# A change to a kernel

A Trainium2 kernel in raw Bass. Each change is traced through the code before it is run; then its result is given, and at the end why.

## The inputs

From the reference program:

~~~python
D_MODEL = 1024
BATCH = 1
SEQ = 1024
DEPTH = 1
D_FF = 2816
CONV_WIDTH = 1024
CONV_HEADS = 16
CONV_K = 3
SSM_WIDTH = 512
SSM_GROUP = 16
SSM_GROUPS = SSM_WIDTH // SSM_GROUP
SSM_STATE = 64
DT_MIN = 0.001
DT_MAX = 0.1
N_MOD = 9
EPS = 1e-6
IN_COLS = 3 * CONV_WIDTH + SSM_WIDTH + 2 * D_MODEL
kernel_name = "hybrid_shortconv_s5_macaron_block"
_drawn_inputs = setup_inputs
def setup_inputs(seed: int = 0) -> dict:
    key = jax.random.key(seed)
    ks = jax.random.split(key, 32)
    L, D, G, P, H = DEPTH, D_MODEL, SSM_GROUPS, SSM_STATE, SSM_GROUP
    nrm = lambda k, shape, s: jax.random.normal(k, shape, jnp.float32) * s
    gain = lambda k: 1.0 + 0.02 * jax.random.normal(k, (L, D), jnp.float32)
    a_im_base = jnp.pi * jnp.arange(P, dtype=jnp.float32)
    return {
        "x": nrm(ks[0], (BATCH, SEQ, D), 1.0),
        "c": nrm(ks[1], (BATCH, D), 1.0),
        "w_ada": nrm(ks[2], (L, D, N_MOD * D), 0.5 * D ** -0.5),
        "b_ada": nrm(ks[3], (L, N_MOD * D), 0.01),
        "g_ffn1": gain(ks[4]),
        "w1_a": nrm(ks[5], (L, D, D_FF), D ** -0.5),
        "w3_a": nrm(ks[6], (L, D, D_FF), D ** -0.5),
        "w2_a": nrm(ks[7], (L, D_FF, D), D_FF ** -0.5),
        "g_mix": gain(ks[8]),
        "w_in": nrm(ks[9], (L, D, IN_COLS), D ** -0.5),
        "conv_w": nrm(ks[10], (L, CONV_K, CONV_WIDTH), CONV_K ** -0.5),
        "w_conv_out": nrm(ks[11], (L, CONV_WIDTH, D), CONV_WIDTH ** -0.5),
        "a_re": -0.5 + nrm(ks[12], (L, G, P), 0.01),
        "a_im": a_im_base + nrm(ks[13], (L, G, P), 0.01),
        "b_re": nrm(ks[14], (L, G, P, H), (2.0 * H) ** -0.5),
        "b_im": nrm(ks[15], (L, G, P, H), (2.0 * H) ** -0.5),
        "c_re": nrm(ks[16], (L, G, H, P), P ** -0.5),
        "c_im": nrm(ks[17], (L, G, H, P), P ** -0.5),
        "log_dt": jax.random.uniform(ks[18], (L, G), jnp.float32,
                                     math.log(DT_MIN), math.log(DT_MAX)),
        "d_skip": nrm(ks[19], (L, SSM_WIDTH), 1.0),
        "w_glu": nrm(ks[20], (L, SSM_WIDTH, SSM_WIDTH), SSM_WIDTH ** -0.5),
        "w_ssm_out": nrm(ks[21], (L, SSM_WIDTH, D), SSM_WIDTH ** -0.5),
        "w_out": nrm(ks[22], (L, D, D), D ** -0.5),
        "g_ffn2": gain(ks[23]),
        "w1_b": nrm(ks[24], (L, D, D_FF), D ** -0.5),
        "w3_b": nrm(ks[25], (L, D, D_FF), D ** -0.5),
        "w2_b": nrm(ks[26], (L, D_FF, D), D_FF ** -0.5),
        "g_final": 1.0 + 0.02 * jax.random.normal(ks[27], (D,), jnp.float32),
    }
def setup_inputs(seed=0):
    import zlib
    import numpy as np
    out = dict(_drawn_inputs(seed))
    spreads = {}
    factors = {'b_ada': 5.455,
     'g_ffn1': 8.0,
     'g_mix': 8.0,
     'a_re': 64.0,
     'a_im': 64.0,
     'b_re': 64.0,
     'b_im': 64.0,
     'c_re': 64.0,
     'c_im': 64.0,
     'log_dt': 64.0,
     'w_glu': 25.608,
     'g_ffn2': 64.0,
     'g_final': 9.717,
     'd_skip': 8.0,
     'w_ssm_out': 7.726}
    for name, (base, spread) in spreads.items():
        noise = np.random.default_rng([zlib.crc32(name.encode()), seed]).standard_normal(out[name].shape)
        drawn = base * np.exp(spread * noise) if base else spread * noise
        out[name] = __import__('jax').numpy.asarray(drawn.astype(out[name].dtype))
    for name, factor in factors.items():
        out[name] = (out[name] * factor).astype(out[name].dtype)
    return out
~~~

## The kernel

This version passes the check below. Parts that the changes do not touch are left out, as marked.

~~~python
from contextlib import ExitStack
import concourse.bass as bass
from concourse import mybir
F32 = mybir.dt.float32
F32R = mybir.dt.float32r
ACT = mybir.ActivationFunctionType
ALU = mybir.AluOpType
P = 128
D = 1024
T = 1024
KD = D // P
HALF = T // 2
J = 8
C = T // J
FF = 2816
FT = FF // P
FIRST_MOD = ((0, 2), (2, KD))
CHUNKS = ((0, 8), (8, 8), (16, 6))
G, H, NS = 32, 16, 64
KP = G // 2
NT = G * H // P
LEVELS = 7
PAD = C // 2
NMOD = 9 * KD
EPS = 1e-6
PI = 3.141592653589793
ROUND = 12582912.0
TWO_PI = (6.28125, 0.0019350051879882812, 3.0199159819104966e-07)
A_, B_, C_, D_ = range(4)
def phases():
    out = [("setup", 0, (2, 1, 4, 4), 0, 2 * KD)]
    def ffn(name, ada):
        for n, (_, count) in enumerate(CHUNKS):
            c = count if ada and n < 2 else 0
            out.append((f"{name}.up{n}", 2 * count, (count, count, c, 0), count, 0))
            out.append((f"{name}.down{n}", KD, (0, 0, 4, 4), 0, 0))
# ... lines 37 to 51 left out
    def __init__(self, slab, unit, g, h):
        self.slab, self.unit, self.g, self.h = slab, unit, g, h
def starts():
    at, slab, unit, g, h = {}, 0, [0, 0, 0, 0], 0, 0
    for name, slabs, units, gs, hs in phases():
        at[name] = At(slab, tuple(unit), g, h)
        slab, g, h = slab + slabs, g + gs, h + hs
        unit = [a + b for a, b in zip(unit, units)]
    return at
ACC = {n: 2 * n + 2 * (KD - 1) * (n - 1) for n in (1, 2, 3)}
def column(ap, m):
    return ap.rearrange("p (m o) -> p m o", o=1)[:, m, :]
def by_act(j):
    return j % 3 == 1
class Steps:
    def __init__(self, engine, semaphore):
        self.engine, self.semaphore, self.base, self.k = engine, semaphore, 0, 0
    def then(self, instruction):
        instruction.then_inc(self.semaphore, 1)
        self.k += 1
        self.engine.wait_ge(self.semaphore, self.base + self.k)
    def enter(self, i, each):
        self.start = self.base + self.k
        self.base, self.k, self.each = self.start + i * each, 0, each
    def leave(self, turns):
        assert self.k == self.each, (self.k, self.each)
        self.base, self.k = self.start + turns * self.each, 0
def block_kernel(nc, a, out):
    at = starts()
    with ExitStack() as ctx:
        base = (nc.sbuf_base + 31) // 32 * 32
        top = [base]
        def region(nbytes):
            at_ = top[0]
            top[0] += nbytes
            return at_
        KB = 1024
        rX, rH, rM, rA = region(32 * KB), region(64 * KB), region(64 * KB), region(16 * KB)
        rRaw, rW, rS = region(16 * KB), region(16 * KB), region(8 * KB)
        def sb(name, shape, offset, dt=F32):
            return nc.alloc_sbuf_tensor_at(name, shape, dt, offset=offset)
# ... lines 93 to 119 left out
        toep = sb("toep", [P, 8, P], rX + 8704)
        sc_a = sb("sc_a", [P, 4, 2, PAD + C], rX + 12800)
        sc_b = sb("sc_b", [P, 4, 2, PAD + C], rX + 18944)
        u_chunk = sb("u_chunk", [P, 8, C], rX + 25088)
        ba = sb("ba", [P, 4, 2, J, H], rA)
# ... lines 125 to 135 left out
        def small(name, shape, dt=F32):
            size = 4
            for n in shape[1:]:
                size *= n
            return sb(name, shape, region((size + 31) // 32 * 32), dt)
# ... lines 141 to 163 left out
        B_ADA, GN, CW, DS, GF = 8, (80, 88, 96), 104, P, P + NT
        SH, SC, GT = (0, 24, 48), (8, 32, 56), (16, 40, 64)
        unit = [ctx.enter_context(nc.psum_tensor(f"unit_{x}", [P, T], F32)) for x in "abcd"]
        x_kept = nc.dram_tensor("x_kept", (P, KD * T), F32).ap()
        u_kept = nc.dram_tensor("u_kept", (NT, P, T), F32).ap()
        y_kept = nc.dram_tensor("y_kept", (NT, P, T), F32).ap()
        sg_kept = nc.dram_tensor("sg_kept", (16, P, T), F32).ap()
        def sem(name):
            return ctx.enter_context(nc.semaphore(name))
# ... lines 173 to 178 left out
        unit_free = [sem(f"unit_free_{x}") for x in "abcd"]
# ... lines 180 to 182 left out
        ada_more = sem("ada_more")
        ada_summed = sem("ada_summed")
# ... lines 185 to 190 left out
        sq_done = sem("sq_done")
        sq_used = sem("sq_used")
        acc_done = sem("acc_done")
        stat_full = sem("stat_full")
# ... lines 195 to 213 left out
        scan_step = sem("scan_step")
        scan_done = sem("scan_done")
        sg_saved = [sem("sg_saved0"), sem("sg_saved1")]
        sg_loaded = [sem("sg_loaded0"), sem("sg_loaded1")]
        y_saved = sem("y_saved")
        y_loaded = sem("y_loaded")
        s_sum = sem("s_sum")
        s_split = sem("s_split")
        s_ready = sem("s_ready")
        gated = sem("gated")
        merged_done = sem("merged_done")
        x_back = sem("x_back")
        y_gained = sem("y_gained")
        out_full = sem("out_full")
        rms_ready = sem("rms_ready")
        o_final_act = sem("o_final_act")
        o_final_dve = sem("o_final_dve")
        stored = sem("stored")
        act_step = sem("act_step")
        dve_step = sem("dve_step")
        block = ctx.enter_context(nc.Block())
        @block.sync
        def _(sp):
            def row(dst, src, first):
                n = src.shape[0]
                sp.dma_start(dst[first:first + n, :], src).then_inc(rows_loaded, 16)
            def tiles(ap):
                return ap.rearrange("(m p) -> m p", p=P)
            row(v_rows, tiles(a["c"][0]), 0)
            row(v_rows, tiles(a["b_ada"][0]), B_ADA)
            for n, name in enumerate(("g_ffn1", "g_mix", "g_ffn2")):
                row(v_rows, tiles(a[name][0]), GN[n])
            row(v_rows, a["conv_w"][0].rearrange("k (m p) -> (k m) p", p=P), CW)
            row(e_rows, tiles(a["d_skip"][0]), 0)
            row(e_rows, tiles(a["g_final"]), NT)
            x_tok = a["x"][0].rearrange("(c j) n -> c j n", j=J)
            for j in range(J):
                sp.dma_start(x_rows[:, j, :], x_tok[:, j, :]).then_inc(x_loaded[j], 16)
            ada = a["w_ada"][0].rearrange("(k p) n -> p k n", p=P)
            for k in range(KD):
                if k == KD - 2:
                    for r, w in enumerate((a["w1_a"][0], a["w3_a"][0])):
                        sp.dma_start(raw[:, r, :, :], w.rearrange("(k p) (f n) -> p k f n", p=P, n=P)[:, :, 0, :]).then_inc(
                            slab_loaded[r], 16)
                sp.dma_start(ada_first[:, k, :], ada[:, k, 0:16 * P]).then_inc(ada_loaded[k], 16)
            def load(s, r, src, tiles_k=KD):
                if not (isinstance(s, int) and s < 4):
                    sp.wait_ge(slab_split, 2 * (s - 3))
                sp.dma_start(raw[:, r, 0:tiles_k, :], src).then_inc(slab_loaded[r], 16)
            def ffn(name, w1, w3, w2, with_ada):
                v1 = w1.rearrange("(k p) (f n) -> p k f n", p=P, n=P)
                v3 = w3.rearrange("(k p) (f n) -> p k f n", p=P, n=P)
                v2 = w2.rearrange("(k p) (m n) -> p k m n", p=P, n=P)
                for n, (f0, count) in enumerate(CHUNKS):
                    here = at[f"{name}.up{n}"].slab
                    many = (4, 3, 0)[n] if with_ada else 0
                    def up(i, e0=0):
                        for e in range(e0, 2):
                            load(here + 4 * i + 2 * e, 2 * e, v1[:, :, f0 + 2 * i + e, :])
                            load(here + 4 * i + 2 * e + 1, 2 * e + 1, v3[:, :, f0 + 2 * i + e, :])
                        if many:
                            first, turn0 = ((16, 0), (48, 8))[n]
                            cols = ada[:, :, first * P:(first + many * count) * P].rearrange(
                                "p k (i m) -> p k i m", m=many * P)
                            for e in range(2):
                                sp.wait_ge(ada_summed, turn0 + 1 + 2 * i + e)
                                sp.dma_start(ada_raw[:, :, 0:many * P], cols[:, :, 2 * i + e, :]).then_inc(ada_more, 16)
                    up(0, 1 if with_ada and n == 0 else 0)
                    with sp.Fori(1, count // 2) as i:
                        up(i)
                    here2 = at[f"{name}.down{n}"].slab
                    with sp.Fori(0, KD // 4) as i:
                        for r in range(4):
                            load(here2 + 4 * i + r, r, v2[:, f0:f0 + count, 4 * i + r, :], count)
            ffn("ffn1", a["w1_a"][0], a["w3_a"][0], a["w2_a"][0], True)
            w_in = a["w_in"][0].rearrange("(k p) (m n) -> p k m n", p=P, n=P)
            def load_parameters():
                def as_states(ap):
                    return ap.rearrange("(k g) p -> (g p) k", g=2)
                with nc.allow_non_contiguous_dma(reason="small parameter tables"):
                    sp.dma_start(lam[:, 0, :], as_states(a["a_re"][0])).then_inc(lam_loaded, 16)
                    sp.dma_start(lam[:, 1, :], as_states(a["a_im"][0])).then_inc(lam_loaded, 16)
                    for g2 in range(2):
                        per = a["log_dt"][0].rearrange("(k g) -> g k", g=2)[g2:g2 + 1, :]
                        sp.dma_start(dt_[NS * g2:NS * g2 + NS, :], per.to_broadcast([NS, KP])).then_inc(lam_loaded, 16)
                    for part, b in enumerate(("b_re", "b_im")):
                        sp.dma_start(b_in[:, part, :, :], a[b][0].rearrange("(k g) p h -> (g p) k h", g=2)).then_inc(b_loaded, 16)
            for r in range(NT):
                if r == 2:
                    sp.wait_ge(x_final, 2 * KD)
                    load_parameters()
                    sp.dma_start(x_kept, x_res[:, :, :].rearrange("p k t -> p (k t)")).then_inc(x_kept_done, 16)
                load(at["u"].slab + r, r, w_in[:, :, 24 + r, :])
            for first, where in ((36, 0), (28, 8)):
                with sp.Fori(0, 2) as i:
                    for r in range(4):
                        load(at["gates"].slab + where + 4 * i + r, r, w_in[:, :, first + 4 * i + r, :])
            def conv_in(name, m0):
                n = 0
                for m in range(m0, m0 + 4):
                    for col in (8, 16, 0):
                        load(at[name].slab + n, n % 4, w_in[:, :, col + m, :])
                        n += 1
            conv_in("conv_in0", 0)
            glu = a["w_glu"][0].rearrange("(k p) (m n) -> p k m n", p=P, n=P)
            for r in range(NT):
                load(at["glu"].slab + r, r, glu[:, :, r, :], NT)
            conv_in("conv_in1", 4)
            w_so = a["w_ssm_out"][0].rearrange("(k p) (m n) -> p k m n", p=P, n=2 * P)
            for r in range(4):
                sp.wait_ge(slab_split, 2 * (at["ssm_out"].slab + r - 3))
                sp.dma_start(raw[:, r, :, :].rearrange("p (k e) n -> p k (e n)", e=2),
                             w_so[:, :, r, :]).then_inc(slab_loaded[r], 16)
            for name, w in (("conv_out", a["w_conv_out"][0]), ("w_out", a["w_out"][0])):
                v = w.rearrange("(k p) (m n) -> p k m n", p=P, n=P)
                with sp.Fori(0, 2) as i:
                    for r in range(4):
                        load(at[name].slab + 4 * i + r, r, v[:, :, 4 * i + r, :])
            ffn("ffn2", a["w1_b"][0], a["w3_b"][0], a["w2_b"][0], False)
            out_tok = out[0].rearrange("(c j) n -> c j n", j=J)
            for j in range(J):
                if by_act(j):
                    sp.wait_ge(o_final_act, sum(by_act(n) for n in range(j + 1)))
                else:
                    sp.wait_ge(o_final_dve, sum(not by_act(n) for n in range(j + 1)))
                sp.dma_start(out_tok[:, j, :], o_out[:, j, :]).then_inc(stored, 16)
            sp.wait_ge(stored, 16 * J)
        @block.gpsimd
        def _(pool):
# ... lines 343 to 349 left out
            def split(i, first):
                for r in range(4):
                    pool.wait_ge(slab_loaded[r], 16 * (i + 1))
                    for part in range(2):
                        rows = slice(part * KD // 2, (part + 1) * KD // 2)
                        if not first or r >= 2:
                            pool.wait_ge((slab_half, slab_used)[part], 4 * i + r - 1)
                        high = w_high[:, r % 2, rows, :]
                        pool.tensor_tensor(high, raw[:, r, rows, :], one, ALU.mult).then_inc(high_split, 1)
                        pool.wait_ge(high_split, 2 * (4 * i + r) + part + 1)
                        pool.tensor_tensor(w_low[:, r % 2, rows, :], raw[:, r, rows, :], high.bitcast(F32),
                                           ALU.subtract).then_inc(slab_split, 1)
# ... lines 362 to 365 left out
        def _(pe):
            def take(u, uses):
                if not (isinstance(uses, int) and uses == 0):
                    pe.wait_ge(unit_free[u], uses)
            def product(u, slot, high, low, kts, ready=None, row=None, s=None):
# ... lines 371 to 386 left out
            def all_used(s, last):
                last.then_inc(slab_used, 1)
                pe.wait_ge(slab_used, s + 1)
                pe.sem_inc(slab_half, 1)
            def slab(s, slot, u, uses, high, low, kts, ready=None):
                pe.wait_ge(slab_split, 2 * s + 1)
                take(u, uses)
                last = product(u, slot, high, low, kts, ready=ready, s=s)
                if kts > KD // 2:
                    last.then_inc(slab_used, 1)
                else:
                    all_used(s, last)
            pe.wait_ge(consts, 4)
            pe.wait_ge(rows_loaded, 8 * 16)
            pe.transpose(unit[A_][:, 0:P], v_rows[:, :], ident[:, :])
            pe.transpose(unit[A_][:, P:P + NT + KD], e_rows[:, :], ident[0:NT + KD, 0:NT + KD]).then_inc(setup_full, 1)
            for j in range(J):
                pe.wait_ge(x_loaded[j], 16)
# ... lines 405 to 409 left out
            def ada_tiles(w, count, u):
                for t in range(count):
                    last = pe.matmul(unit[u][:, t:t + 1], w[:, t * P:(t + 1) * P], ones[:, 0:1], start=True, stop=True)
                last.then_inc(ada_full, 1)
            take(A_, 1)
            for half in range(2):
                for m in range(KD):
                    pe.wait_ge(sq_done, KD * half + m + 1)
                    pe.matmul(unit[A_][:, HALF * half:HALF * half + HALF], ones[:, :], sq[:, m, :], start=(m == 0),
                              stop=(m == KD - 1)).then_inc(sq_used, 1)
            def statistics(n, half):
                t = slice(HALF * half, HALF * half + HALF)
                pe.wait_ge(acc_done, ACC[n] + 2 * (KD - 2) + half + 1)
                pe.matmul(unit[C_][:, t], ones[:, :], s1[:, t], start=True, stop=False)
                pe.wait_ge(sq_done, 2 * KD * n + 2 * (KD - 1) + 2 * half)
                pe.matmul(unit[C_][:, t], ones[:, :], s0[:, t], start=False, stop=True).then_inc(stat_full, 1)
# ... lines 426 to 432 left out
            def first_pair(s, uses, h0, between):
                pe.wait_ge(slab_split, 2 * s + 3)
                for u in (A_, B_):
                    take(u, uses[u])
                for half in range(2):
                    t = slice(HALF * half, HALF * half + HALF)
                    for k in range(KD):
# ... lines 440 to 442 left out
                        if half == 0 and k == KD // 2:
                            pe.wait_ge(slab_split, 2 * s + 4)
                        for u in (A_, B_):
                            wh, wl = w_high[:, u, k, :], w_low[:, u, k, :]
                            for part, (w, x) in enumerate(((wh, h_high), (wh, h_low), (wl, h_high))):
# ... lines 448 to 453 left out
            def up(name, n, i, with_ada):
                here = at[f"{name}.up{n}"]
                if isinstance(i, int):
                    first_pair(here.slab, here.unit, here.h - 2 * KD,
                               (lambda: None) if name == "ffn1" else (lambda: statistics(2, 1)))
                else:
                    slab(here.slab + 2 * i, 0, A_, here.unit[A_] + i, h_high, h_low, KD)
                if with_ada and n < 2:
                    pe.wait_ge(ada_summed, 8 * n + i + 2)
                    take(C_, here.unit[C_] + i)
                    ada_tiles(ada_sum, 4 - n, C_)
                if not isinstance(i, int):
                    slab(here.slab + 2 * i + 1, 1, B_, here.unit[B_] + i, h_high, h_low, KD)
            def down(name, kts, i):
                here = at[name]
                for e in range(2):
                    slab(here.slab + 2 * i + e, e, C_ + e, here.unit[C_ + e] + i, g_high, g_low, kts,
                         (g_ready, here.g - kts))
# ... lines 472 to 492 left out
            def downs(name, kts, n):
                with pe.Fori(0, KD // 2 if n is None else KD // 2 - 1) as i:
                    down(name, kts, i)
                if n is not None:
                    last_pair(name, kts, n)
            ends = at["end"]
            def back(m, i, e):
                pe.wait_ge(y_gained, m + 1)
                take(e, ends.unit[e] + i)
                for j in range(J):
                    last = pe.transpose(unit[e][:, j * P:(j + 1) * P], y_gain[:, e, j * P:(j + 1) * P], ident[:, :])
                last.then_inc(out_full, 1)
            def last_down(i, count):
                here = at["ffn2.down2"]
                for e in range(2):
                    slab(here.slab + 2 * i + e, e, C_ + e, here.unit[C_ + e] + i, g_high, g_low, count,
                         (g_ready, here.g - count))
                    if e == 1:
                        back(2 * i, i, 0)
                    elif not isinstance(i, int):
                        back(2 * i - 1, i - 1, 1)
            def ffn(name, with_ada):
# ... lines 515 to 528 left out
            def turn_c():
                pe.wait_ge(c_loaded, 16 * 2)
                take(D_, here.unit[D_])
                for part in range(2):
                    for k in range(KP):
                        col = (part * KP + k) * H
                        last = pe.transpose(unit[D_][:, col:col + H], c_rows[:, part, k, :], ident[0:H, 0:H])
                last.then_inc(ssm_full, 1)
                statistics(1, 1)
# ... lines 538 to 541 left out
            def gates(t):
                def gate_slab(q_):
                    slab(here.slab + 4 * t + q_, q_ % 2, q_ % 2, here.unit[q_ % 2] + 2 * t + q_ // 2, h_high, h_low, KD)
# ... lines 545 to 578 left out
                for g2 in range(2):
                    rows = slice(NS * g2, NS * g2 + NS)
                    for kk in range(4):
                        dst = unit[D_][:, (4 * g2 + kk) * P:(4 * g2 + kk + 1) * P]
                        pe.matmul(dst, toep[:, 4 * g2 + kk, :], u_chunk[:, 2 * kk + g2, :], start=True, stop=False)
                        for part in range(2):
                            last = pe.matmul(dst, ca[rows, kk, part, 1:9, :].rearrange("p d h -> p (d h)"),
                                             sc_b[rows, kk, part, PAD:], start=False, stop=(part == 1))
                last.then_inc(ssm_full, 1)
                gate_slab(3)
            with pe.Fori(0, NT) as t:
                gates(t)
            def conv_in(name):
                here = at[name]
                with pe.Fori(0, 2) as i:
                    for e in range(2):
                        for n, u in enumerate((A_, B_, C_)):
                            slab(here.slab + 6 * i + 3 * e + n, (3 * e + n) % 2, u, here.unit[u] + 2 * i + e,
                                 h_high, h_low, KD)
# ... lines 598 to 626 left out
        def _(act):
# ... lines 628 to 630 left out
            def square(m, half, added):
                t = slice(HALF * half, HALF * half + HALF)
                act.wait_ge(acc_done, added)
                act.activation(s0[:, t], x_res[:, m, t], ACT.Square).then_inc(sq_done, 1)
            def square_end(n, e, half):
                act.wait_ge(x_final, 2 * KD * (n - 1) + 2 * (KD - 2) + 2 * half + e + 1)
                square(KD - 2 + e, half, ACC[n] + 2 * (KD - 2) + (half - 1 if e == 0 else half + 1))
            def load_sqrt():
                return act.activation(table[:, :], eps[:, :], ACT.Sqrt)
            for half in range(2):
# ... lines 641 to 649 left out
                for m in range(KD):
                    if half == 1:
                        act.wait_ge(sq_used, m + 1)
                    act.activation(sq[:, m, :], x_res[:, m, t], ACT.Square).then_inc(sq_done, 1)
            def norm(n, h0):
                def root(half):
                    t = slice(HALF * half, HALF * half + HALF)
                    if n == 0:
                        act.wait_ge(sq_used, KD * (half + 1))
                    else:
                        act.wait_ge(stat_full, 2 * (n - 1) + half + 1)
                    act.activation(s0[:, t], unit[C_ if n else A_][:, t], ACT.Sqrt, bias=eps[:, 0:1],
                                   scale=1.0 / D).then_inc(root_done, 1)
                root(0)
                if n == 0:
                    root(1)
                else:
                    square_end(n, 0, 1)
                for step in range(2 * KD):
                    if n > 0 and step == 2:
                        square_end(n, 1, 1)
                    if n > 0 and step == 6:
                        root(1)
                    half, m = divmod(step, KD)
                    t = slice(HALF * half, HALF * half + HALF)
# ... lines 675 to 683 left out
            def up(name, n):
                here = at[f"{name}.up{n}"]
                with act.Fori(0, CHUNKS[n][1]) as i:
                    act.wait_ge(slab_used, here.slab + 2 * i + 1)
                    act.activation(s0[:, :], unit[A_][:, :], ACT.Silu).then_inc(unit_free[A_], 1)
                    act.wait_ge(unit_free[B_], here.unit[B_] + i + 1)
                    act.activation(g_high[:, i, :], s1[:, :], ACT.Copy).then_inc(g_split, 1)
            def down_squares(n):
                with act.Fori(0, KD - 2) as m:
                    for half in range(2):
                        act.wait_ge(x_final, 2 * KD * (n - 1) + 2 * m + half + 1)
                        square(m, half, ACC[n] + 2 * m + half - 1)
                for e in range(2):
                    square_end(n, e, 0)
# ... lines 698 to 714 left out
            def load_u(t):
                if isinstance(t, int) and t == 0:
                    act.wait_ge(u_kept_done[0], 16)
                else:
                    act.wait_ge(ssm_full, 1 + 4 * t)
                u_src = u_kept.rearrange("t (g h) (j c) -> j t h g c", h=H, j=J)
                for j in range(J):
                    act.dma_start(u_chunk[H * j:H * j + H, :, :], u_src[j][t]).then_inc(u_loaded, 16)
# ... lines 723 to 734 left out
                def gate_slab(q_):
                    act.wait_ge(slab_used, here.slab + 4 * t + q_ + 1)
                    if not first or q_ >= 2:
                        act.wait_ge(sg_saved[q_ % 2], 16 * (2 * t + q_ // 2))
                    act.activation(stage[q_ % 2][:, :], unit[q_ % 2][:, :], ACT.Sigmoid).then_inc(unit_free[q_ % 2], 1)
                    act.wait_ge(unit_free[q_ % 2], here.unit[q_ % 2] + 2 * t + q_ // 2 + 1)
                    act.dma_start(sg_kept.rearrange("(t q) p n -> q t p n", q=4)[q_][t], stage[q_ % 2][:, :]).then_inc(sg_saved[q_ % 2], 16)
# ... lines 742 to 774 left out
            def conv_in(name):
                here = at[name]
                with act.Fori(0, 4) as m:
                    act.wait_ge(slab_used, here.slab + 3 * m + 1)
                    act.wait_ge(unit_free[B_], here.unit[B_] + m)
                    act.activation(s0[:, :], unit[A_][:, :], ACT.Copy).then_inc(unit_free[A_], 1)
            for stage_ in range(2):
                act.wait_ge(sg_saved[stage_], 16 * 8)
# ... lines 783 to 795 left out
            def sg_load(n, e):
                act.dma_start(stage[e][:, :], sg_kept[n]).then_inc(sg_loaded[e], 16)
# ... lines 798 to 812 left out
                def conv_out(i, more):
                    for e in range(2):
                        m = 2 * i + e
                        act.wait_ge(unit_free[e], here.unit[e] + i + 1)
                        if more:
                            sg_load(m + 10, e)
                        act.wait_ge(merged_done, m + 1)
                        act.activation(g_high[:, m, :], merged[:, :], ACT.Copy).then_inc(g_split, 1)
                        act.dma_start(x_res[:, m, :], x_tiles[m]).then_inc(x_back, 16)
                with act.Fori(0, KD // 2 - 1) as i:
                    conv_out(i, True)
                conv_out(KD // 2 - 1, False)
            own.then(load_sqrt())
            down_squares(2)
            norm(2, at["norm2"].h)
            for n in range(3):
                up("ffn2", n)
            here, ends = at["ffn2.down2"], at["end"]
            with act.Fori(0, KD // 2) as i:
                for e in range(2):
                    m = 2 * i + e
                    for half in range(2):
                        act.wait_ge(x_final, 4 * KD + 2 * m + half + 1)
                        square(m, half, ACC[3] + 2 * m + half - 1)
                act.wait_ge(out_full, 2 * i + 1)
                act.activation(o_rows[:, :, :].rearrange("p j (m n) -> p m j n", n=P)[:, 2 * i, :, :],
                               unit[A_][:, :].rearrange("p (j n) -> p j n", n=P), ACT.Copy).then_inc(unit_free[A_], 1)
            act.wait_ge(stat_full, 5)
            act.activation(rms[:, :], unit[C_][:, 0:J], ACT.Sqrt, bias=eps[:, 0:1], scale=1.0 / D).then_inc(root_done, 1)
            act.wait_ge(unit_free[B_], ends.unit[B_] + 4)
            act.wait_ge(rms_ready, 1)
            for j in range(J):
                if by_act(j):
                    act.activation(o_out[:, j, :], o_rows[:, j, :], ACT.Copy, scale=rms[:, j:j + 1]).then_inc(o_final_act, 1)
        @block.vector
        def _(dve):
            own = Steps(dve, dve_step)
            mul, add, sub = ALU.mult, ALU.add, ALU.subtract
            dve.wait_ge(setup_full, 1)
            dve.tensor_copy(vt[:, :], unit[A_][:, 0:P + NT + KD]).then_inc(vt_ready, 1)
            dve.wait_ge(vt_ready, 1)
            dve.sem_inc(unit_free[A_], 1)
            for j in range(0, J, 2):
                dve.wait_ge(setup_full, 2 + j)
                dve.tensor_copy(x_res[:, :, j * C:(j + 1) * C],
                                unit[C_][:, :].rearrange("p (m c) -> p m c", c=C)).then_inc(unit_free[C_], 1)
            def accumulate(half, squared, count):
                t = slice(HALF * half, HALF * half + HALF)
                dve.wait_ge(sq_done, squared + 1)
                dve.tensor_tensor(s1[:, t], s1[:, t], s0[:, t], add).then_inc(acc_done, 1)
                dve.wait_ge(acc_done, count + 1)
            def clear_sums(n):
                for half in range(2):
                    dve.memset(s1[:, HALF * half:HALF * half + HALF], 0.0).then_inc(acc_done, 1)
                dve.wait_ge(acc_done, ACC[n])
            def root(n, half):
                t = slice(HALF * half, HALF * half + HALF)
                dve.wait_ge(root_done, 2 * n + half + 1)
                own.then(dve.reciprocal(rstd[n][:, t], s0[:, t]))
            def ada_columns(dst, src, count, loaded=None):
                for k in range(KD):
                    if loaded is not None:
                        if k == KD - 3:
                            root(0, 0)
                            root(0, 1)
                            dve.sem_inc(unit_free[A_], 1)
                        dve.wait_ge(loaded[k], 16)
                    by = cond[:, k:k + 1]
                    if k == 0:
                        last = dve.tensor_scalar(dst[:, 0:count], src[:, k, 0:count], by, None, mul)
                    else:
                        last = dve.scalar_tensor_tensor(out=dst[:, 0:count], in0=src[:, k, 0:count], scalar=by,
                                                        in1=dst[:, 0:count], op0=mul, op1=add)
                    if k < KD - 1:
                        own.then(last)
                last.then_inc(ada_summed, 1)
            dve.wait_ge(cond_ready, 1)
            ada_columns(ada_first_sum, ada_first, 16 * P, ada_loaded)
            def derive_scale(n, k0=0, k1=KD):
                return dve.scalar_tensor_tensor(out=scale[n][:, k0:k1], in0=mod[:, SC[n] + k0:SC[n] + k1], scalar=1.0,
                                                in1=vt[:, GN[n] + k0:GN[n] + k1], op0=add, op1=mul)
            def first_mod(part):
                k0, k1 = FIRST_MOD[part]
                dve.wait_ge(ada_full, part + 1)
                for first in (SH[0], SC[0]):
                    a0, a1 = first + k0, first + k1
                    own.then(dve.tensor_tensor(mod[:, a0:a1], unit[B_][:, HALF * part + a0:HALF * part + a1],
                                               vt[:, B_ADA + a0:B_ADA + a1], add))
                derive_scale(0, k0, k1).then_inc(mod_done, 1)
                dve.wait_ge(mod_done, part + 1)
            def norm(n, h0, end=None):
                def scaled(step):
                    half, m = divmod(step, KD)
                    t = slice(HALF * half, HALF * half + HALF)
                    if step >= 4:
                        dve.wait_ge(h_ready, h0 + step - 3)
                    dve.tensor_tensor(xr[n][:, step % 4, :], x_res[:, m, t], rstd[n][:, t], mul).then_inc(xr_done, 1)
                def low(step):
                    half, m = divmod(step, KD)
                    t = slice(HALF * half, HALF * half + HALF)
                    if n == 1 and step == KD // 2:
                        dve.wait_ge(ssm_full, 1)
                    dve.wait_ge(h_split, h0 + step + 1)
                    dve.tensor_tensor(h_low[:, m, t], xr[n][:, step % 4, :], h_high[:, m, t].bitcast(F32),
                                      sub).then_inc(h_ready, 1)
                if n > 0:
                    root(n, 0)
                    end(0, 1)
                ahead = 3
                for step in range(ahead):
                    scaled(step)
                if n == 0:
                    first_mod(0)
                for step in range(2 * KD):
                    if step == 1 and n > 0:
                        end(1, 1)
                    low(step)
                    if step == 1 and n == 0:
                        first_mod(1)
                        dve.sem_inc(unit_free[B_], 1)
                    if step + ahead == KD and n > 0:
                        root(n, 1)
                        dve.sem_inc(unit_free[C_], 1)
                    if step + ahead < 2 * KD:
                        scaled(step + ahead)
                dve.wait_ge(h_ready, h0 + 2 * KD)
            norm(0, 0)
            def up(name, n, with_ada):
                here = at[f"{name}.up{n}"]
                with_ada = with_ada and n < 2
                with dve.Fori(0, CHUNKS[n][1]) as i:
                    if with_ada:
                        first, many = ((16, 4), (48, 3))[n]
                        own.enter(i, KD - 1)
                        dve.wait_ge(ada_more, 16 * (8 * n + i + 1))
                        ada_columns(ada_sum, ada_raw, many * P)
                        cols = slice(first, first + 8 * many)
                        dve.wait_ge(ada_full, 8 * n + i + 3)
                        dve.tensor_tensor(
                            mod[:, cols].rearrange("p (i t) -> p i t", t=many)[:, i, :], unit[C_][:, 0:many],
                            vt[:, B_ADA + first:B_ADA + first + 8 * many].rearrange("p (i t) -> p i t", t=many)[:, i, :],
                            add).then_inc(unit_free[C_], 1)
                    dve.wait_ge(unit_free[A_], here.unit[A_] + i + 1)
                    dve.wait_ge(slab_used, here.slab + 2 * i + 2)
                    dve.tensor_tensor(s1[:, :], s0[:, :], unit[B_][:, :], mul).then_inc(unit_free[B_], 1)
                    dve.wait_ge(g_split, here.g + i + 1)
                    dve.tensor_tensor(g_low[:, i, :], s1[:, :], g_high[:, i, :].bitcast(F32), sub).then_inc(g_ready, 1)
                    dve.wait_ge(g_ready, here.g + i + 1)
                if with_ada:
                    own.leave(CHUNKS[n][1])
            def down(name, g, n=None):
                here = at[name]
                def tile(m, i, e):
                    dve.wait_ge(slab_used, here.slab + m + 1)
                    if n is None:
                        dve.scalar_tensor_tensor(out=x_res[:, m, :], in0=unit[C_ + e][:, :], scalar=column(g, m),
                                                 in1=x_res[:, m, :], op0=mul, op1=add).then_inc(unit_free[C_ + e], 1)
                        return
                    for half in range(2):
                        t = slice(HALF * half, HALF * half + HALF)
                        dve.scalar_tensor_tensor(out=x_res[:, m, t], in0=unit[C_ + e][:, t], scalar=column(g, m),
                                                 in1=x_res[:, m, t], op0=mul, op1=add).then_inc(x_final, 1)
                    dve.wait_ge(x_final, 2 * KD * (n - 1) + 2 * m + 2)
                    dve.sem_inc(unit_free[C_ + e], 1)
                    if n == 3:
                        if not isinstance(i, int) or i > 0:
                            dve.wait_ge(out_full, m - 1)
                        dve.tensor_scalar(y_gain[:, e, :], x_res[:, m, :], column(vt[:, GF:GF + KD], m), None,
                                          mul).then_inc(y_gained, 1)
                    if not isinstance(m, int) or m < KD - 1:
                        for half in range(2):
                            accumulate(half, 2 * KD * n + 2 * m + half, ACC[n] + 2 * m + half)
                def back(m, i):
                    dve.wait_ge(out_full, m + 1)
                    dve.tensor_copy(o_rows[:, :, :].rearrange("p j (m n) -> p m j n", n=P)[:, m, :, :],
                                    unit[B_][:, :].rearrange("p (j n) -> p j n", n=P)).then_inc(unit_free[B_], 1)
                def pair(i):
                    tile(2 * i, i, 0)
                    if n == 3 and (not isinstance(i, int) or i > 0):
                        back(2 * i - 1, i)
                    tile(2 * i + 1, i, 1)
# ... lines 994 to 996 left out
                else:
# ... lines 998 to 1004 left out
                    def end(e, half):
                        m = KD - 2 + e
                        t = slice(HALF * half, HALF * half + HALF)
                        if half == 0:
                            dve.wait_ge(pair_half, 2 * (n - 1) + e + 1)
                        else:
                            dve.wait_ge(slab_used, here.slab + m + 1)
                        dve.scalar_tensor_tensor(out=x_res[:, m, t], in0=unit[C_ + e][:, t], scalar=g[:, m:m + 1],
                                                 in1=x_res[:, m, t], op0=mul, op1=add).then_inc(x_final, 1)
                        count = 2 * (KD - 2) + 2 * half + e
                        dve.wait_ge(x_final, 2 * KD * (n - 1) + count + 1)
                        if half == 1:
                            dve.sem_inc(unit_free[C_ + e], 1)
                        if e == 0:
                            accumulate(half, 2 * KD * n + count, ACC[n] + 2 * (KD - 2) + half)
# ... lines 1020 to 1022 left out
            def half_gate(n, k):
                return dve.tensor_scalar(gate[k][:, :], mod[:, GT[n]:GT[n] + KD], 0.5, None, mul)
# ... lines 1025 to 1040 left out
            Q = [x[:, :] for x in q]
            def tt(out_, x, y, op):
                own.then(dve.tensor_tensor(out_, x, y, op))
            def ts(out_, x, c0, c1, op0, op1=None):
                if op1 is None:
                    own.then(dve.tensor_scalar(out_, x, c0, None, op0))
                else:
                    own.then(dve.tensor_scalar(out_, x, c0, c1, op0, op1))
            dve.wait_ge(trig_act, 1)
            dve.tensor_tensor(Q[0], lr, dt_[:, :], mul).then_inc(trig, 1)
            tt(Q[1], li, dt_[:, :], mul)
            ts(Q[2], Q[1], 1.0 / (2 * PI), ROUND, mul, add)
            ts(Q[2], Q[2], ROUND, None, sub)
            for part in TWO_PI:
                own.then(dve.scalar_tensor_tensor(out=Q[1], in0=Q[2], scalar=-part, in1=Q[1], op0=mul, op1=add))
            ts(Q[1], Q[1], 3.1415925, -3.1415925, ALU.min, ALU.max)
            ts(Q[6], Q[1], -1.0, None, mul)
            tt(Q[6], Q[6], Q[1], ALU.max)
            dve.tensor_scalar(Q[2], Q[6], -1.0, PI / 2, mul, add).then_inc(trig, 1)
            dve.wait_ge(trig_act, 4)
            tt(pw[:, 0, 1, :], Q[3], Q[5], mul)
            tt(pw[:, 1, 1, :], Q[3], Q[4], mul)
            own.then(dve.memset(pw[:, 0, 0, :], 1.0))
            own.then(dve.memset(pw[:, 1, 0, :], 0.0))
            def cmul(dst, x, y, t0, t1):
                tt(t0, x[0], y[0], mul)
                tt(t1, x[1], y[1], mul)
                tt(dst[0], t0, t1, sub)
                tt(t0, x[0], y[1], mul)
                tt(t1, x[1], y[0], mul)
                tt(dst[1], t0, t1, add)
            for half in (1, 2, 4):
                src = [pw[:, part, 1:half + 1, :] for part in range(2)]
                by = [pw[:, part, half:half + 1, :].to_broadcast([P, half, KP]) for part in range(2)]
                dst = [pw[:, part, half + 1:2 * half + 1, :] for part in range(2)]
                t0, t1 = (tmp[:, x, 0:half * KP].rearrange("p (d k) -> p d k", k=KP) for x in range(2))
                cmul(dst, src, by, t0, t1)
            for j in range(J):
                own.then(dve.tensor_copy(pv[:, :, j, :], pw[:, :, J - 1 - j, :]))
            tt(Q[0], lr, lr, mul)
            tt(Q[1], li, li, mul)
            tt(Q[0], Q[0], Q[1], add)
            own.then(dve.reciprocal(Q[0], Q[0]))
            ts(Q[1], pw[:, 0, 1, :], 1.0, None, sub)
            ai = pw[:, 1, 1, :]
            tt(Q[2], Q[1], lr, mul)
            tt(Q[3], ai, li, mul)
            tt(Q[2], Q[2], Q[3], add)
            tt(Q[2], Q[2], Q[0], mul)
            tt(Q[3], ai, lr, mul)
            tt(Q[4], Q[1], li, mul)
            tt(Q[3], Q[3], Q[4], sub)
            tt(Q[3], Q[3], Q[0], mul)
            dve.wait_ge(b_loaded, 32)
            wide = [x.rearrange("p (k o) -> p k o", o=1).to_broadcast([P, KP, H]) for x in (Q[2], Q[3])]
            t0, t1 = (tmp[:, x, 0:KP * H].rearrange("p (k h) -> p k h", h=H) for x in range(2))
            cmul([b_bar[:, part, :, :] for part in range(2)], [b_in[:, part, :, :] for part in range(2)], wide, t0, t1)
            dve.wait_ge(x_kept_done, 16)
            dve.memset(toep[:, :, :], 0.0).then_inc(toep_clear, 1)
            dve.wait_ge(ssm_full, 1)
            own.then(dve.tensor_copy(c_mat[:, :, :, :].rearrange("p r k h -> p (r k h)"), unit[D_][:, 0:2 * KP * H]))
            dve.sem_inc(unit_free[D_], 1)
            def scan_setup():
                for l in range(LEVELS):
                    if l == 0:
                        for part in range(2):
                            own.then(dve.tensor_copy(lv[:, 0, part, :], pw[:, part, 8, :]))
                    else:
                        prev = [lv[:, l - 1, part, :] for part in range(2)]
                        cmul([lv[:, l, part, :] for part in range(2)], prev, prev, Q[6], Q[7])
                ts(lv[:, :, 2, :], lv[:, :, 1, :], -1.0, None, mul)
                own.then(dve.memset(sc_a[:, :, :, :], 0.0))
                own.then(dve.memset(sc_b[:, :, :, :], 0.0))
            def batch(t):
                dve.wait_ge(ssm_full, 1 + 4 * t)
                four = "p d (t k) -> p t k d"
                powers = [pw[:, part, :, :].rearrange(four, k=4)[:, t, :, :] for part in range(2)]
                late = [pv[:, part, :, :].rearrange(four, k=4)[:, t, :, :] for part in range(2)]
                bb = [b_bar[:, part, :, :].rearrange("p (t k) h -> p t k h", k=4)[:, t, :, :] for part in range(2)]
                cc = [c_mat[:, part, :, :].rearrange("p (t k) h -> p t k h", k=4)[:, t, :, :] for part in range(2)]
                for part in range(2):
                    own.then(dve.tensor_copy(b_now[:, :, part, :], bb[part]))
                def product(dst, powers_, x, n, conjugate):
                    (pr, pi), (xr_, xi) = ([y.rearrange("p k (d o) -> p k d o", o=1).to_broadcast([P, 4, n, H])
                                            for y in powers_],
                                           [y.rearrange("p k (o h) -> p k o h", o=1).to_broadcast([P, 4, n, H]) for y in x])
                    t0, t1 = (tmp[:, y, 0:4 * n * H].rearrange("p (k d h) -> p k d h", k=4, h=H) for y in range(2))
                    tt(t0, pr, xr_, mul)
                    tt(t1, pi, xi, mul)
                    tt(dst[:, :, 0, :, :], t0, t1, sub)
                    tt(t0, pr, xi, mul)
                    tt(t1, pi, xr_, mul)
                    if conjugate:
                        own.then(dve.scalar_tensor_tensor(out=dst[:, :, 1, :, :], in0=t0, scalar=-1.0, in1=t1,
                                                          op0=mul, op1=sub))
                    else:
                        tt(dst[:, :, 1, :, :], t0, t1, add)
                product(ba, late, bb, J, False)
                product(ca, powers, cc, J + 1, True)
                dve.sem_inc(ba_ready, 1)
                if isinstance(t, int):
                    scan_setup()
                dve.wait_ge(ssm_full, 4 + 4 * t)
                own.then(dve.tensor_copy(
                    sc_a[:, :, :, PAD + 1:PAD + C].rearrange("p k r c -> p (k r) c"),
                    unit[C_][:, :].rearrange("p (n c) -> p n c", c=C)[:, :, 0:C - 1]))
                dve.sem_inc(unit_free[C_], 1)
                n = 0
                for pair in range(2):
                    for l in range(LEVELS):
                        src, dst = ((sc_a, sc_b), (sc_b, sc_a))[l % 2]
                        off = 1 << l
                        now, then = slice(PAD, PAD + C), slice(PAD - off, PAD + C - off)
                        for to, from_, x, plus in ((0, 0, 0, src), (1, 1, 0, src), (0, 1, 2, dst), (1, 0, 1, dst)):
                            for kk in (2 * pair, 2 * pair + 1):
                                by = lv[:, l, x, :].rearrange("p (t k) -> p t k", k=4)[:, t, kk:kk + 1]
                                if n >= 2:
                                    dve.wait_ge(scan_step, 4 * 4 * LEVELS * t + n - 1)
                                dve.scalar_tensor_tensor(
                                    out=dst[:, kk, to, now], in0=src[:, kk, from_, then], scalar=by,
                                    in1=plus[:, kk, to, now], op0=mul, op1=add).then_inc(scan_step, 1)
                                n += 1
                dve.wait_ge(scan_step, 4 * 4 * LEVELS * (t + 1))
                dve.sem_inc(scan_done, 1)
            batch(0)
            with dve.Fori(1, NT) as t:
                own.enter(t - 1, 2 + 12 + 1)
                batch(t)
            own.leave(NT - 1)
            dve.wait_ge(y_loaded, 16 * NT)
            for t in range(NT):
                dve.scalar_tensor_tensor(out=u_all[:, t, :], in0=u_all[:, t, :], scalar=vt[:, DS + t:DS + t + 1],
                                         in1=y_all[:, t, :], op0=mul, op1=add).then_inc(s_sum, 1)
            def s_low_part(t, before):
                dve.wait_ge(s_split, before + t + 1)
                dve.tensor_tensor(s_low[:, t, :], u_all[:, t, :], s_high[:, t, :].bitcast(F32), sub).then_inc(s_ready, 1)
            for t in range(NT):
                s_low_part(t, 0)
            own.then(dve.memset(gv[:, 0:2, 0:1], 0.0))
            def conv_in(name, m0):
                here = at[name]
                with dve.Fori(0, 4) as m:
                    own.enter(m, 4)
                    dve.wait_ge(unit_free[A_], here.unit[A_] + m + 1)
                    dve.wait_ge(slab_used, here.slab + 3 * m + 2)
                    dve.tensor_tensor(gv[:, 2:, :].rearrange("p j c -> p (j c)"), s0[:, :], unit[B_][:, :],
# ... lines 1187 to 1189 left out
                    def tap(k):
                        return column(vt[:, CW + k * KD + m0:CW + k * KD + m0 + 4], m)
                    def steps(j):
                        return gv[:, j:j + J, :].rearrange("p j c -> p (j c)")
# ... lines 1194 to 1244 left out
            dve.wait_ge(rms_ready, 1)
            dve.wait_ge(unit_free[A_], at["end"].unit[A_] + 4)
            dve.wait_ge(unit_free[B_], at["end"].unit[B_] + 4)
            for j in range(J):
                if not by_act(j):
                    dve.tensor_scalar(o_out[:, j, :], o_rows[:, j, :], rms[:, j:j + 1], None, mul).then_inc(o_final_dve, 1)
_INS = ['x', 'c', 'w_ada', 'b_ada', 'g_ffn1', 'w1_a', 'w3_a', 'w2_a', 'g_mix', 'w_in', 'conv_w', 'w_conv_out',
        'a_re', 'a_im', 'b_re', 'b_im', 'c_re', 'c_im', 'log_dt', 'd_skip', 'w_glu', 'w_ssm_out', 'w_out',
        'g_ffn2', 'w1_b', 'w3_b', 'w2_b', 'g_final']
def kernel(**inputs):
# ... lines 1255 to 1260 left out
    for name in _INS:
        v = _np.ascontiguousarray(inputs[name])
        arrays[f"in_{name}"] = v
        args[name] = nc.dram_tensor(f"in_{name}", v.shape, _mybir.dt.from_np(v.dtype), kind="ExternalInput").ap()
    out = nc.dram_tensor("out", (1, T, D), _mybir.dt.float32, kind="ExternalOutput").ap()
# ... lines 1266 to 1269 left out
~~~

## The check

Each version is built for the chip and then run in the instruction-level simulator with its race detector on. The run must end, and the outputs must be finite and agree with the reference within bounds. A version can fail by a data race, a semaphore race, a deadlock, NaN or inf, wrong values, a read of memory that it has not written, or a refusal by the build. The simulator fills memory that was never written with NaN and refuses most reads of bytes that still belong to an earlier tile.

## Change 1, to the kernel above

~~~diff
--- before.py
+++ after.py
@@ -275,6 +275,8 @@
                             first, turn0 = ((16, 0), (48, 8))[n]
                             cols = ada[:, :, first * P:(first + many * count) * P].rearrange(
                                 "p k (i m) -> p k i m", m=many * P)
+                            if n == 0 and isinstance(i, int):
+                                sp.wait_ge(sq_used, 2 * KD)
                             for e in range(2):
                                 sp.wait_ge(ada_summed, turn0 + 1 + 2 * i + e)
                                 sp.dma_start(ada_raw[:, :, 0:many * P], cols[:, :, 2 * i + e, :]).then_inc(ada_more, 16)
@@ -874,8 +876,6 @@
                     if loaded is not None:
                         if k == KD - 3:
                             root(0, 0)
-                            root(0, 1)
-                            dve.sem_inc(unit_free[A_], 1)
                         dve.wait_ge(loaded[k], 16)
                     by = cond[:, k:k + 1]
                     if k == 0:
@@ -923,6 +923,8 @@
                     scaled(step)
                 if n == 0:
                     first_mod(0)
+                    root(0, 1)
+                    dve.sem_inc(unit_free[A_], 1)
                 for step in range(2 * KD):
                     if step == 1 and n > 0:
                         end(1, 1)
@@ -1109,8 +1111,8 @@
                         prev = [lv[:, l - 1, part, :] for part in range(2)]
                         cmul([lv[:, l, part, :] for part in range(2)], prev, prev, Q[6], Q[7])
                 ts(lv[:, :, 2, :], lv[:, :, 1, :], -1.0, None, mul)
-                own.then(dve.memset(sc_a[:, :, :, :], 0.0))
-                own.then(dve.memset(sc_b[:, :, :, :], 0.0))
+                own.then(dve.memset(sc_a[:, :, :, 0:PAD + 1], 0.0))
+                own.then(dve.memset(sc_b[:, :, :, 0:PAD], 0.0))
             def batch(t):
                 dve.wait_ge(ssm_full, 1 + 4 * t)
                 four = "p d (t k) -> p t k d"
~~~

### Trace

1. The hunks.
- Hunk 1 (SP, `up` of ffn1, n == 0, int i): adds `sp.wait_ge(sq_used, 2 * KD)`, value 16, before the `ada_raw` loads.
- Hunk 2 (DVE, `ada_columns`): removes `root(0, 1)` and `sem_inc(unit_free[A_], 1)` at k == 5. With them go the waits `root_done >= 2` and one `dve_step`.
- Hunk 3 (DVE, `norm(0)`): puts both after `first_mod(0)`. Touches `s0[:, 512:1024]`, `rstd[0][:, 512:1024]`, `unit_free[A_]`.
- Hunk 4 (`scan_setup`): memsets shrink to columns 0:65 of `sc_a` and 0:64 of `sc_b` (PAD = 64, C = 128, width 192).

2. Can the new SP wait deadlock? `sq_used` gets 16 increments from the PE setup matmuls (2 halves × 8). These need `take(A_, 1)`, met by the DVE increment after the `vt` copy, and `sq_done`, whose squares need the x loads issued earlier by SP. SP has issued all `ada_first` loads and raw slabs 0 to 3 before it blocks. No printed line increments `sq_used` later, so 16 is reached and final. ffn2 has `many == 0` and skips the wait.

3. Why hunk 1 pairs with hunk 2. Before, `ada_summed >= 1` followed `root(0, 1)`, which followed `root_done >= 2`, which followed `sq_used >= 16`. So the first `ada_raw` DMA was ordered after every PE read of `sq`. After hunk 2, `ada_summed` 1 implies only `root(0, 0)`, so `sq_used >= 8`. The new wait restores `sq_used >= 16`; each ACT square precedes its matmul through `sq_done`, so the writes of `sq` are covered too. The allocations of `ada_raw`, `sq`, `s0`, `rstd` are left out.

4. What else leaves the ordering of that DMA? ACT `root(1)` (reads `unit[A_]` half 1, writes `s0` half 1) and the DVE reciprocal (writes `rstd[0]` half 1). The first `ada_raw` load can now overlap both. Does `ada_raw` share bytes with `s0` or `rstd[0]`? For `s0`: in the old code the same DMA stream runs during `up`, where SP waits only on `ada_summed` while ACT writes `s0` by Silu; the two are live together. For `rstd[0]`: the old DMA, released by `ada_summed >= 1`, already overlapped `scaled(step)`, which reads `rstd[0]` after `ada_columns` returns. An alias would have corrupted it there, so neither shares bytes.

5. Does `rstd[0]` half 1 alias `ada_first` or its sum? The write moves later, after `ada_columns` and `first_mod(0)`; `rstd[0]` was live from k == 5 on, so a shorter lifetime adds no overlap.

6. First read of `rstd[0]` half 1. `scaled(0..2)` use half 0, written at k == 5. `scaled(8)` is issued at step 5 (5 + 3), after `root(0, 1)`, whose `own.then` waits for the reciprocal to complete. The Trainium skill page "VectorE: DVE Perf Modes" names such a semaphore as one cure for a stale same-engine read after write, and it is present. The number of `own` steps is unchanged and lies outside any `enter`/`leave`.

7. Does the moved wait close a cycle? `root_done >= 2` comes from ACT, which runs `root(0)` and `root(1)` before its step loop and needs only `sq_used >= 16`. `first_mod(0)` waits `ada_full >= 1`, produced by PE from `ada_summed`; the printed `ada_tiles` waits on nothing from `unit_free[A_]`, and the setup lines that produce `ada_full` are partly left out. PE's `take(A_, 2)` in `first_pair` needs the second increment, now after `first_mod(0)`. `first_mod(1)` at step 1 waits `ada_full >= 2`, possibly produced inside `first_pair` (partly left out); the increment is issued before the step loop, so it precedes that wait.

8. Is `unit[A_]` released safely? The increment still follows `root_done >= 2`, so ACT's PSUM reads are complete. Values stay 1 then 2, both from DVE in order. ACT's Silu write to `s0` waits `slab_used`, behind `take(A_, 2)`, behind the reciprocal's read of `s0`. PE setup writes of `unit[B_]` are another pair of banks from `unit[A_]`.

9. Hunk 4, the scan reads. The copy fills `sc_a` columns 65:192 (127 columns) for all kk and r; the memset fills 0:65; full coverage. Level 0: off 1, reads `sc_a` 63:191 and 64:192, writes `sc_b` 64:192; entries with `plus = dst` come after both `plus = src` writes, ordered by `scan_step` two back. Level 1: reads `sc_b` 62:190, pad from the memset, the rest from level 0, writes `sc_a` 64:192. Level 6: off 64, reads `sc_a` 0:128, writes `sc_b`. PE reads `sc_b[..., PAD:]`, all written. Column 64 of `sc_a` is rewritten at odd levels as scalar × zero pad + zero, as before. The removed zeros were overwritten before any read. Ordering against `x_res` in rX: the scan writes still follow `x_kept_done >= 16`.

10. Forecast. No printed line yields a fault. The riskiest access is the first `ada_raw` DMA, freed from `root(0, 1)`; `sp.wait_ge(sq_used, 2 * KD)` closes it against `sq`. Residual risk lies in left-out setup lines. The version should pass.

Verdict before the run: it passes the check (chance of passing: 80 in 100).

### Result

The version passed the check.

## Why change 1 passed

A near version failed with a data race:

~~~text
RaceCondition: Single-core race (core 0)
WRITE(ada_raw_62) without proper synchronization with prior op READ(sq_63) which is PE instruction #75, but this WRITE is only synchronized with PE instructions through #74. The current op is SDMA packets on HWDGE queue of SP (qSPDynamicHW) engines 0,1,2,3,4,5,6,7,8,9,10,11,12,13,14,15 (#28 on engine 0).
Prior Instruction I-1426 :  PE Matmult wait:S[sq_done]>=9 out=[dt.float32@unit_a_set+512:[[1024, 128], [1, 512]]] in=[dt.float32@sq_63_set:[[4096, 128], [1, 512]], dt.float32@ones_95_set:[[128, 128], [1, 128]]] start_tensor_calc=True stop_tensor_calc=False tile_size=(128, 128) tile_position=(0, 0)  update:S[sq_used]++1
[cut]
~~~

From that version to this one:

~~~diff
--- before.py
+++ after.py
@@ -276,4 +276,6 @@
                             cols = ada[:, :, first * P:(first + many * count) * P].rearrange(
                                 "p k (i m) -> p k i m", m=many * P)
+                            if n == 0 and isinstance(i, int):
+                                sp.wait_ge(sq_used, 2 * KD)
                             for e in range(2):
                                 sp.wait_ge(ada_summed, turn0 + 1 + 2 * i + e)
@@ -921,7 +923,7 @@
                     scaled(step)
                 if n == 0:
+                    first_mod(0)
                     root(0, 1)
                     dve.sem_inc(unit_free[A_], 1)
-                    first_mod(0)
                 for step in range(2 * KD):
                     if step == 1 and n > 0:
@@ -1110,6 +1112,6 @@
                         cmul([lv[:, l, part, :] for part in range(2)], prev, prev, Q[6], Q[7])
                 ts(lv[:, :, 2, :], lv[:, :, 1, :], -1.0, None, mul)
-                own.then(dve.memset(sc_a[:, :, :, :], 0.0))
-                own.then(dve.memset(sc_b[:, :, :, :], 0.0))
+                own.then(dve.memset(sc_a[:, :, :, 0:PAD + 1], 0.0))
+                own.then(dve.memset(sc_b[:, :, :, 0:PAD], 0.0))
             def batch(t):
                 dve.wait_ge(ssm_full, 1 + 4 * t)
~~~

The weak place is the first `ada_raw` load. The near version's message names the pair: WRITE(ada_raw_62) by SP's DMA against READ(sq_63) by a PE matmul, so the two tensors share bytes. In the original kernel this was covered through a chain: `root(0, 1)` sat inside `ada_columns`, so `ada_summed >= 1` came after `root_done >= 2`, which ACT raises only after `sq_used >= 16`.

Both versions move `root(0, 1)` out of `ada_columns`. Then `ada_summed >= 1` implies only `root(0, 0)`, hence `sq_used >= 8`. The message matches that count: the DMA is synchronized through PE #74, and the racing I-1426 waits `sq_done >= 9` and writes `unit_a_set+512`, the first matmul of half 1.

This version adds `sp.wait_ge(sq_used, 2 * KD)` before the load. Each of the 16 matmuls carries its own `then_inc(sq_used, 1)`, so 16 means every read of `sq` is complete, and each ACT write of `sq` precedes its matmul through `sq_done`.

The rule, from the message and the code: a DMA that overwrites bytes that another engine's compute instructions read must be issued behind a wait, direct or through a chain, that shows the last reader complete. The Trainium skill page "DMA: Bandwidth & Descriptors" states that DMA engines do not wait on semaphores; the issuing sequencer does. No run on a chip is shown.

The trace in hindsight. Step 3 decided it: its count, `sq_used >= 8` without the new wait and 16 with it, matches the near version's message (I-1426 waits `sq_done >= 9`).

One clause of step 4 is false: in `up`, SP does not wait only on `ada_summed`, since `load` also waits on `slab_split` for every slab from 4 on.

Step 3 inferred the sharing of `ada_raw` and `sq` with the allocations left out; the message confirms it. Steps 4 and 5 argued aliasing from lifetimes, not from offsets. Step 7 rested on the partly left-out setup lines that produce `ada_full` and part of `first_pair`. Step 8's claim that `take(A_, uses)` waits for 2 rests on the partly printed `phases`. The pass settles these doubts for the simulator only.

To carry over. When a wait is moved out from before a semaphore increment in raw Bass, list what each waiter on that semaphore was ordered after through it, and recount what remains. Check especially DMAs into hand-placed SBUF tensors that may share bytes with an earlier buffer.
